# A change to a kernel

A Trainium2 kernel in raw Bass. Each change is traced through the code before it is run; then its result is given, and at the end why.

## The inputs

From the reference program:

~~~python
D_MODEL = 1024
BATCH = 1
SEQ = 512
DEPTH = 1
CHUNK = 64
RMS_EPS = 1e-6
SSD_HEADS = 16
SSD_HEAD_DIM = 64
SSD_INNER = SSD_HEADS * SSD_HEAD_DIM
SSD_GROUPS = 2
SSD_STATE = 128
CONV_K = 4
CONV_DIM = SSD_INNER + 2 * SSD_GROUPS * SSD_STATE
ATTN_HEADS = 16
ATTN_KV_HEADS = 4
ATTN_HEAD_DIM = 64
ATTN_WIDTH = ATTN_HEADS * ATTN_HEAD_DIM
KV_WIDTH = ATTN_KV_HEADS * ATTN_HEAD_DIM
WINDOW = 128
WINDOW_CHUNKS = WINDOW // CHUNK
BAND = WINDOW_CHUNKS * CHUNK
N_BRANCH = 2
IN_SPLITS = (SSD_INNER, CONV_DIM, SSD_HEADS, ATTN_WIDTH, KV_WIDTH, KV_WIDTH, N_BRANCH * D_MODEL)
IN_WIDTH = SSD_INNER + CONV_DIM + SSD_HEADS + ATTN_WIDTH + 2 * KV_WIDTH + N_BRANCH * D_MODEL
N_EXPERTS = 64
TOP_K = 6
N_ROUTE_GROUPS = 8
TOPK_GROUPS = 4
EXPERT_FF = 256
SHARED_FF = 256
ROUTE_SCALE = 2.5
kernel_name = "hybrid_ssd_swa_moe_adaln_block"
_drawn_inputs = setup_inputs
def setup_inputs(seed: int = 0) -> dict:
    key = jax.random.key(seed)
    ks = jax.random.split(key, 32)
    L, D = DEPTH, D_MODEL
    f32 = jnp.float32
    nrm = lambda k, shape, s: jax.random.normal(k, shape, f32) * s
    dt0 = jnp.exp(jax.random.uniform(ks[8], (L, SSD_HEADS), f32, np.log(1e-3), np.log(1e-1)))
    return {
        "x": nrm(ks[0], (BATCH, SEQ, D), 1.0),
        "c": nrm(ks[1], (BATCH, D), 1.0),
        "ada_w": nrm(ks[2], (L, D, 6 * D), 0.5 * D ** -0.5),
        "ada_b": nrm(ks[3], (L, 6 * D), 0.02),
        "norm1_g": 1.0 + nrm(ks[4], (L, D), 0.02),
        "w_in": nrm(ks[5], (L, D, IN_WIDTH), D ** -0.5),
        "conv_w": nrm(ks[6], (L, CONV_K, CONV_DIM), CONV_K ** -0.5),
        "conv_b": nrm(ks[7], (L, CONV_DIM), 0.02),
        "dt_bias": dt0 + jnp.log(-jnp.expm1(-dt0)),
        "a_log": jnp.log(jax.random.uniform(ks[9], (L, SSD_HEADS), f32, 1.0, 16.0)),
        "d_skip": 1.0 + nrm(ks[10], (L, SSD_HEADS), 0.1),
        "ssd_norm_g": 1.0 + nrm(ks[11], (L, SSD_INNER), 0.02),
        "attn_sinks": nrm(ks[12], (L, ATTN_HEADS), 0.5),
        "w_branch_ssd": nrm(ks[13], (L, SSD_INNER, D), SSD_INNER ** -0.5),
        "w_branch_attn": nrm(ks[14], (L, ATTN_WIDTH, D), ATTN_WIDTH ** -0.5),
        "w_out": nrm(ks[15], (L, D, D), D ** -0.5),
        "norm2_g": 1.0 + nrm(ks[16], (L, D), 0.02),
        "router_w": nrm(ks[17], (L, D, N_EXPERTS), D ** -0.5),
        "router_bias": nrm(ks[18], (L, N_EXPERTS), 0.01),
        "exp_w_gate": nrm(ks[19], (L, N_EXPERTS, D, EXPERT_FF), D ** -0.5),
        "exp_w_up": nrm(ks[20], (L, N_EXPERTS, D, EXPERT_FF), D ** -0.5),
        "exp_w_down": nrm(ks[21], (L, N_EXPERTS, EXPERT_FF, D), EXPERT_FF ** -0.5),
        "sh_w_gate": nrm(ks[22], (L, D, SHARED_FF), D ** -0.5),
        "sh_w_up": nrm(ks[23], (L, D, SHARED_FF), D ** -0.5),
        "sh_w_down": nrm(ks[24], (L, SHARED_FF, D), SHARED_FF ** -0.5),
        "final_g": 1.0 + nrm(ks[25], (D,), 0.02),
    }
def setup_inputs(seed=0):
    import zlib
    import numpy as np
    out = dict(_drawn_inputs(seed))
    spreads = {}
    factors = {'norm1_g': 3.068,
     'conv_b': 3.757,
     'ssd_norm_g': 10.93,
     'attn_sinks': 36.648,
     'final_g': 22.302,
     'd_skip': 34.236,
     'norm2_g': 3.753}
    for name, (base, spread) in spreads.items():
        noise = np.random.default_rng([zlib.crc32(name.encode()), seed]).standard_normal(out[name].shape)
        drawn = base * np.exp(spread * noise) if base else spread * noise
        out[name] = __import__('jax').numpy.asarray(drawn.astype(out[name].dtype))
    for name, factor in factors.items():
        out[name] = (out[name] * factor).astype(out[name].dtype)
    return out
~~~

## The kernel

This version passes the check below. Parts that the changes do not touch are left out, as marked.

~~~python
from contextlib import ExitStack
import concourse.bass as bass
from concourse import mybir
ALU = mybir.AluOpType
ACT = mybir.ActivationFunctionType
AX = mybir.AxisListType
F32 = mybir.dt.float32
U32 = mybir.dt.uint32
I32 = mybir.dt.int32
P = 128
SEQ = 512
D = 1024
T = SEQ // P
KC = D // P
# ... lines 15 to 20 left out
XBC = D + 2 * GROUPS * STATE
# ... lines 22 to 29 left out
OFF_XBC = D
# ... lines 31 to 39 left out
FF = 256
ROUTE_SCALE = 2.5
WB = 256
RING = 4
HALF = P // 2
SLOTS = 6
FIXED = 4
SINGLES = 20
PAIRED = SINGLES - FIXED
LAST = 6
SEQ0 = FIXED + 3 * PAIRED
KINDS = "FP" * FIXED + "SPSPSSP" * (PAIRED // 4)
BEFORE = len(KINDS)
NBLK = SEQ // HALF
NROW = SEQ * TOPK
NTAB = 2 * LAST + NROW // HALF + 2 * LAST
NONE = 65536.0
EMPTY = NBLK * NE
UNTIL_MERGED = 700
def plan():
    ranks = {"F": iter(range(FIXED)), "S": iter(range(FIXED, SINGLES)), "P": iter(range(SINGLES, SEQ0))}
    units = [[next(ranks[kind]) for _ in range(1 + (kind == "P"))] for kind in KINDS]
    used = [r for unit in units for r in unit] + list(range(SEQ0, NE))
    loads = list(range(FIXED)) + [r for r in used if r >= FIXED]
    slot, nth, refill = {}, {}, [[] for _ in units]
    for i, r in enumerate(loads):
        slot[r] = i if i < SLOTS else slot[used[i - SLOTS]]
        nth[r] = 1 + sum(slot[q] == slot[r] for q in loads[:i])
        if i >= SLOTS and r < SEQ0:
            refill[[used[i - SLOTS] in unit for unit in units].index(True)].append(r)
    return units, slot, nth, refill, loads[FIXED:SLOTS]
UNITS, SLOT, NTH, REFILL, FIRST = plan()
def hybrid_ssd_swa_moe_adaln_block(nc, a):
    w_in = a["w_in"][0].rearrange("(k p) c -> p k c", k=KC)
    w_ssd = a["w_branch_ssd"][0].rearrange("(p k) c -> p k c", k=KC)
    w_att = a["w_branch_attn"][0].rearrange("(k p) c -> p k c", k=KC)
    w_out = a["w_out"][0].rearrange("(k p) c -> p k c", k=KC)
    ada = a["ada_w"][0].rearrange("(p k) c -> p k c", k=KC)
    x_v = a["x"][0].rearrange("(t p) d -> p t d", p=P)
    blocks = [(w_in, OFF_XBC + WB * i) for i in range(XBC // WB)]
    blocks += [(w_in, OFF_Z + WB * i) for i in range(D // WB)]
    blocks += [(w_in, OFF_Q + WB * i) for i in range(D // WB)]
    blocks += [(w_in, OFF_K), (w_in, OFF_V)]
    blocks += [(w_ssd, WB * i) for i in range(D // WB)]
    for i in range(D // WB):
        blocks += [(w_in, OFF_G + WB * i), (w_in, OFF_G + D + WB * i), (w_att, WB * i)]
    blocks += [(w_out, WB * i) for i in range(D // WB)]
    BLK_Z = XBC // WB
    BLK_Q = BLK_Z + D // WB
    BLK_K = BLK_Q + D // WB
    BLK_V = BLK_K + 1
    BLK_S = BLK_V + 1
    BLK_M = BLK_S + D // WB
    BLK_OUT = BLK_M + 3 * (D // WB)
    JOB_XBC = 0
    JOB_Z = JOB_XBC + NXBC
    JOB_Q = JOB_Z + T * (D // WB)
    JOB_K = JOB_Q + PAIRS
    JOB_V = JOB_K + 2
    JOBS = JOB_V + T
    fills = iter(range(JOB_Q, JOBS))
    FILL = [[next(fills) for _ in range(2 if g in (0, 9) else 1)] for g in range(3 * T)]
    NVEC = 11
    NROWS = 5
# ... lines 104 to 109 stand in the diff
    w_up = a["exp_w_up"][0].rearrange("e (p k) f -> e p k f", k=KC)
    w_down = a["exp_w_down"][0].rearrange("e (p j) d -> e p j d", j=2)
    norm_d = nc.dram_tensor("norm_rows", [SEQ, D], F32, kind="Internal").ap()
    decay_d = nc.dram_tensor("decay_sums", [T, HEADS, P], F32, kind="Internal").ap()
    list_d = nc.dram_tensor("token_lists", [SEQ * NE, 4], F32, kind="Internal").ap()
    rows_d = nc.dram_tensor("expert_rows", [NROW, D], F32, kind="Internal").ap()
    out_v = a["out"][0].rearrange("(t p) d -> p t d", p=P)
    with ExitStack() as ctx:
        def tile(own, name, shape, dt=F32):
            return own.enter_context(nc.sbuf_tensor(name, shape, dt))
        def sem(name):
            return ctx.enter_context(nc.semaphore(name))
        h = tile(ctx, "h", [P, T, D])
        g2_row = tile(ctx, "g2_row", [P, D])
        mod2 = tile(ctx, "mod2", [P, 2, KC])
        ident = tile(ctx, "ident", [P, P])
        ones = tile(ctx, "ones", [P, P])
        tri = tile(ctx, "tri", [P, P])
        mhalf = tile(ctx, "mhalf", [P, 8])
        ps = ctx.enter_context(nc.psum_tensor("ps", [P, 8, BANK], F32))
        with ExitStack() as own:
            g1_row = tile(own, "g1_row", [P, D])
            work = tile(own, "work", [P, 3 * D])
            ring = tile(own, "ring", [P, RING, KC, WB])
            raw = tile(own, "raw", [P, NXBC, SEQ + TAPS - 1])
            n1T = tile(own, "n1T", [P, KC, SEQ])
            xbcT = tile(own, "xbcT", [P, NXBC, SEQ])
            siluz = tile(own, "siluz", [P, T, D])
            attT = tile(own, "attT", [P, PAIRS, SEQ])
            seg = tile(own, "seg", [P, HEADS, P])
            turned = tile(own, "turned", [P, PAIRS, P])
            btok = tile(own, "btok", [P, GROUPS * STATE])
            kdup = tile(own, "kdup", [P, KV, SEQ])
            v_even = tile(own, "v_even", [P, T, KV * HD])
            v_odd = tile(own, "v_odd", [P, T - 1, KV * HD])
            alibi = tile(own, "alibi", [P, PAIRS, P])
            state = tile(own, "state", [P, D])
            w_dt = tile(own, "w_dt", [P, KC, HEADS])
            vec = tile(own, "vec", [P, 64])
            cb = tile(own, "cb", [P, GROUPS, P])
            vrows = tile(own, "vrows", [5 * NXBC + 3 * KC, P])
            vcols = tile(own, "vcols", [P, 5 * NXBC + 3 * KC])
            small = tile(own, "small", [P, 144])
            dts = tile(own, "dts", [P, T, 2, HEADS])
            dtb = tile(own, "dtb", [HEADS, 4])
            sinks = tile(own, "sinks", [P, HEADS])
            sinkc = tile(own, "sinkc", [P, PAIRS])
            mx = tile(own, "mx", [P, 2, PAIRS])
            nmx = tile(own, "nmx", [P, 2, PAIRS])
            dsink = tile(own, "dsink", [P, 2, PAIRS])
            rsum = tile(own, "rsum", [P, 2, PAIRS])
            esink = tile(own, "esink", [P, 2, PAIRS])
            den = tile(own, "den", [P, 2, PAIRS])
            uss = tile(own, "uss", [P, GROUPS])
            urs = tile(own, "urs", [P, GROUPS])
        with ExitStack() as own:
            lists = tile(own, "lists", [P, NBLK * NE + 1, 4])
            gu_lo = tile(own, "gu_lo", [P, 2, 2, KC, FF])
            dn_lo = tile(own, "dn_lo", [P, 2, 2, D])
            gated = tile(own, "gated", [P, 2, FF])
            hid = tile(own, "hid", [P, FF])
            hidT = tile(own, "hidT", [P, 2, P])
            tie = tile(own, "tie", [HALF, NE])
            iota_q = tile(own, "iota_q", [HALF, NTAB])
# ... lines 174 to 229 left out
        def gu(s):
            return gu_lo[:, s - 2, :, :, :] if s in (2, 3) else gu_hi[:, s if s < 2 else s - 2, :, :, :]
# ... lines 232 to 237 left out
        n2T = gu(FIXED).rearrange("p a k f -> p (a k f)").rearrange("p (k t) -> p k t", k=KC)
        sh_gu, sh_dn = gu(FIXED + 1), dn(FIXED + 1)
# ... lines 240 to 250 left out
        blank = hn[:, T - 1, :]
        junk = gu(FIXED).rearrange("p a k f -> p (a k f)")
        fin_g = xsT[:, 0, :, :].rearrange("p k c -> p (k c)")
        widths = [KC * NE, NE, TOPK * NE, NE, RGROUPS * 8, RGROUPS * RGROUPS, RGROUPS * RGROUPS, P, RGROUPS * RGROUPS,
                  NE, NE, NE, T * RGROUPS, T * 8, T * 8, T * TOPK, T * TOPK, P, T, T * 4, T * TOPK * 4]
        routing = xsT[:, :, :, :].rearrange("p b k c -> p (b k c)")
        spans = [routing[:, sum(widths[:i]):sum(widths[:i + 1])] for i in range(len(widths))]
        r_w = spans[0].rearrange("p (k e) -> p k e", k=KC)
        r_b, biased = spans[1], spans[3]
        tmp = spans[2].rearrange("p (k e) -> p k e", k=TOPK)
        top2 = spans[4].rearrange("p (g w) -> p g w", w=8)
        cmp, eq = (spans[i].rearrange("p (g h) -> p g h", g=RGROUPS) for i in (5, 6))
        strict, iota_e = spans[7], spans[9]
        low = spans[8].rearrange("p (g h) -> p g h", g=RGROUPS)
        two_tiles, three_tiles = spans[10], spans[11]
        nth_of, place0 = spans[17], spans[18]
        entry0 = spans[19].rearrange("p (t w) -> p t w", t=T)
        parts0 = spans[20].rearrange("p (t w k) -> p t w k", t=T, w=4)
        gs, top8, indf, s6, p6 = (spans[i].rearrange("p (t w) -> p t w", t=T) for i in range(12, 17))
        w_slot = [sem(f"w_slot{i}") for i in range(RING)]
        x_in = [sem(f"x_in{t}") for t in range(T)]
        vec_in, rows_in, c_in = sem("vec_in"), sem("rows_in"), sem("c_in")
        early_in = [sem(f"early_in{i}") for i in range(KC)]
        late_in = [sem(f"late_in{i}") for i in range(4)]
        late_used = sem("late_used")
        const_step, const = sem("const_step"), sem("const")
        mean_done, root_done = sem("mean_done"), sem("root_done")
        squares, normed = sem("squares"), sem("normed")
        act_prep = sem("act_prep")
        early_done = sem("early_done")
        mod_ready, mod_done = sem("mod_ready"), sem("mod_done")
        xT_ready, n1_done = sem("xT_ready"), sem("n1_done")
        dve_step = sem("dve_step")
        dt_ready, proj_ready = sem("dt_ready"), sem("proj_ready")
        proj_read = [sem(f"proj_read{i}") for i in range(2)]
        raw_done, conv_done, xbc_done = sem("raw_done"), sem("conv_done"), sem("xbc_done")
        dt_biased, dt_act = sem("dt_biased"), sem("dt_act")
        dtT_done, dtok_ready, dtok_done = sem("dtT_done"), sem("dtok_ready"), sem("dtok_done")
        tok_ready, xtok_done, btok_done = sem("tok_ready"), sem("xtok_done"), sem("btok_done")
        ex_in, ex_done = sem("ex_in"), sem("ex_done")
        xdt_done, xdec_done, skip_done = sem("xdt_done"), sem("xdec_done"), sem("skip_done")
        summed_ready, summed_done, summed_out = sem("summed_ready"), sem("summed_done"), sem("summed_out")
        decay_in, seg_done, decay_done, m_done = sem("decay_in"), sem("seg_done"), sem("decay_done"), sem("m_done")
        y_ready, y_read, state_done = sem("y_ready"), sem("y_read"), sem("state_done")
        usq_in, usq_done, u_done = sem("usq_in"), sem("usq_done"), sem("u_done")
        uT_ready, uT_done = sem("uT_ready"), sem("uT_done")
        s_ready, s_read, nmx_done, exp_done = sem("s_ready"), sem("s_read"), sem("nmx_done"), sem("exp_done")
        prob_done, pT_ready, pT_done = sem("prob_done"), sem("pT_ready"), sem("pT_done")
        att_ready, att_done = sem("att_ready"), sem("att_done")
        late_ready, late_read = sem("late_ready"), sem("late_read")
        b_ready, b_done = sem("b_ready"), sem("b_done")
        g_ready, g_sig, g_ssd, g_read, merged_done = sem("g_ready"), sem("g_sig"), sem("g_ssd"), sem("g_read"), sem("merged_done")
        o_ready, o_read = sem("o_ready"), sem("o_read")
        rconst_step, rconst = sem("c2_step"), sem("c2")
        small_in, shared_in, fin_in = sem("small_in"), sem("shared_in"), sem("fin_in")
        rows_counted = sem("rows_counted")
        h_done, hn_done, hn_out = sem("h_done"), sem("hn_done"), sem("hn_out")
        hT_ready, n2_act, n2_dve = sem("hT_ready"), sem("n2_act"), sem("n2_dve")
        logt_ready, score_done = sem("logt_ready"), sem("score_done")
        routed, counted, ordered = sem("routed"), sem("counted"), sem("ordered")
        PLACE, OVER, MARK = range(T + 1, T + 4)
        ORDER, TABLE = range(T + 1, T + 3)
        blank_out, listed, lists_in, lists_rest = sem("blank_out"), sem("listed"), sem("lists_in"), sem("lists_rest")
        sgu_ready, sgate_done, shid_done, sht_ready, shT_done, sy_ready, sy_read = (
            sem("sgu_ready"), sem("sgate_done"), sem("shid_done"), sem("sht_ready"), sem("shT_done"), sem("sy_ready"),
# ... lines 316 to 321 stand in the diff
        scattered = [sem(f"scattered{b}") for b in range(2)]
        exT_ready, exT_act, exT_dve = sem("exT_ready"), sem("exT_act"), sem("exT_dve")
        gu_ready, gate_done, hid_done = sem("gu_ready"), sem("gate_done"), sem("hid_done")
        ht_ready, hT_done, ey_ready, ey_dve = sem("ht_ready"), sem("hidT_done"), sem("ey_ready"), sem("ey_dve")
        tail_sum, fsq_in, fin_done, stored = sem("tail_sum"), sem("fsq_in"), sem("fin_done"), sem("stored")
        block = ctx.enter_context(nc.Block())
        def block_used(n):
            if n < BLK_Z:
                return proj_ready, JOB_XBC + 2 * (n + 1)
            if n < BLK_Q:
                return proj_ready, JOB_Z + T * (n - BLK_Z + 1)
            if n < BLK_V:
                return proj_ready, JOB_Q + 2 * (n - BLK_Q + 1)
            if n < BLK_S:
                return proj_ready, JOBS
            if n < BLK_M:
                return b_ready, 2 * (n - BLK_S + 1)
            if n < BLK_OUT:
                return g_ready, 2 * (n - BLK_M + 1)
            return o_ready, T * (D // WB)
# ... lines 342 to 348 stand in the diff
        def load_turns(eng):
            eng.wait_ge(ordered, TABLE)
            return eng.value_load(turns_i[0:1, 0:1], min_val=0, max_val=4) + 1
        @block.sync
        def _(sp):
            def load_block(n):
                w, col = blocks[n]
                if n >= RING:
                    sp.wait_ge(*block_used(n - RING))
                sp.dma_start(ring[:, n % RING, :, :], w[:, :, col:col + WB]).then_inc(w_slot[n % RING], 16)
            def load_rows(part):
                ks = PARTS[part]
                for n in range(OUTER // 2):
                    w, col = blocks[n]
                    sp.dma_start(ring[:, n, ks, :], w[:, ks, col:col + WB]).then_inc(w_slot[part], 16)
            def load_chunk(k):
                for half in range(2):
                    sp.dma_start(early[k][:, :, half, :], ada[:, :, D * half + P * k:D * half + P * k + P])\
                        .then_inc(early_in[k], 16)
            load_chunk(0)
            for t in range(T):
                sp.dma_start(xn[:, t, :], x_v[:, t, :]).then_inc(x_in[t], 16)
            load_rows(0)
            load_chunk(1)
            load_rows(1)
            load_chunk(2)
            load_rows(2)
            for k in range(3, KC):
                load_chunk(k)
            load_block(OUTER // 2)
            sp.dma_start(w_dt[:, :, :], w_in[:, :, OFF_DT:OFF_DT + HEADS]).then_inc(vec_in, 16)
            for dst, src in [
                (dtb[:, 0:1], a["dt_bias"][0].rearrange("(h o) -> h o", o=1)),
                (dtb[:, 1:2], a["a_log"][0].rearrange("(h o) -> h o", o=1)),
                (ab[0], a["ada_b"][0, 3 * D:4 * D].rearrange("(p k) -> p k", k=KC)),
                (ab[1], a["ada_b"][0, 4 * D:5 * D].rearrange("(p k) -> p k", k=KC)),
                (gssd, a["ssd_norm_g"][0].rearrange("(p k) -> p k", k=KC)),
                (n2g, a["norm2_g"][0].rearrange("(p k) -> p k", k=KC)),
                (dskip, a["d_skip"][0:1, :].broadcast_to([P, HEADS])),
                (sinks[:, :], a["attn_sinks"][0:1, :].broadcast_to([P, HEADS])),
            ]:
                sp.dma_start(dst, src).then_inc(vec_in, 16)
            sp.dma_start(g1_row[:, :], a["ada_b"][0:1, 2 * D:3 * D].broadcast_to([P, D])).then_inc(vec_in, 16)
            sp.dma_start(g2_row[:, :], a["ada_b"][0:1, 5 * D:6 * D].broadcast_to([P, D])).then_inc(vec_in, 16)
            for n in range(RING, len(blocks)):
                load_block(n)
            sp.wait_ge(merged_done, KC)
            sp.dma_start(r_w[:, :, :], a["router_w"][0].rearrange("(p k) e -> p k e", k=KC)).then_inc(small_in, 16)
            sp.dma_start(r_b, a["router_bias"][0:1, :].broadcast_to([P, NE])).then_inc(small_in, 16)
            sp.dma_start(sh_gu[:, 0, :, :], a["sh_w_gate"][0].rearrange("(p k) f -> p k f", k=KC)).then_inc(shared_in, 16)
            sp.dma_start(sh_gu[:, 1, :, :], a["sh_w_up"][0].rearrange("(p k) f -> p k f", k=KC)).then_inc(shared_in, 16)
            sp.dma_start(sh_dn, a["sh_w_down"][0].rearrange("(p j) d -> p j d", j=2)).then_inc(shared_in, 16)
# ... lines 401 to 408 stand in the diff
                if e == FIXED // 2:
                    sp.wait_ge(o_ready, T * (D // WB))
                load_gu(e, e)
                load_dn(e, e)
            sp.wait_ge(ordered, ORDER)
            def expert(r):
                return sp.value_load(order[0:1, r:r + 1], min_val=0, max_val=NE - 1)
            ids = [expert(r) for r in FIRST]
            sp.wait_ge(sgu_ready, T)
            sp.wait_ge(gathered[0], 16)
            load_gu(FIXED, ids[0])
            load_dn(FIXED, ids[0])
            load_gu(FIXED + 1, ids[1])
            sp.wait_ge(sy_ready, T)
            load_dn(FIXED + 1, ids[1])
            downs = []
            for un in range(BEFORE):
                ids = [expert(r) for r in REFILL[un]]
                if ids:
                    sp.wait_ge(gu_ready, un + 1)
                    for r, e in zip(REFILL[un], ids):
                        load_gu(SLOT[r], e)
                if downs:
                    sp.wait_ge(ey_ready, un)
                    for r, e in downs:
                        load_dn(SLOT[r], e)
                downs = list(zip(REFILL[un], ids))
            count = load_turns(sp)
            with sp.Fori(0, count) as j:
                for m in range(LAST):
                    ids = [sp.value_load(table[0:1, bass.ds(j * (2 * LAST) + (2 * m + i), 1)], min_val=0,
                                         max_val=EMPTY) & (NE - 1) for i in range(2)]
                    slots = [SLOT[SEQ0 + 2 * m + i] for i in range(2)]
                    for i in range(2):
                        sp.to_reg(ids[i])
                    sp.wait_ge(gu_ready, j * LAST + (BEFORE - SLOTS // 2 + m + 1))
                    for i in range(2):
                        load_gu(slots[i], ids[i])
                    sp.wait_ge(ey_ready, j * LAST + (BEFORE - SLOTS // 2 + m + 1))
                    for i in range(2):
                        load_dn(slots[i], ids[i])
            units, each = count * LAST + BEFORE, count * (16 * LAST // 2) + 16 * BEFORE // 2
            sp.to_reg(units), sp.to_reg(each)
            sp.wait_ge(exT_act, units + 1)
            sp.wait_ge(exT_dve, units + 1)
            sp.dma_start(fin_g, a["final_g"].rearrange("(o d) -> o d", o=1).broadcast_to([P, D])).then_inc(fin_in, 16)
            for b in range(2):
                sp.wait_ge(scattered[b], each)
            sp.wait_ge(ey_ready, units)
            rows_v = rows_d.rearrange("(t p k) d -> p t (k d)", p=P, k=TOPK)
            for t in range(T):
                for part in range(3):
                    sp.dma_start(two_rows(t, part), rows_v[:, t, 2 * D * part:2 * D * part + 2 * D]).then_inc(rows_in_part(t, part)[0], 16)
            for t in range(T):
                sp.wait_ge(fin_done, t + 1)
                sp.dma_start(out_v[:, t, :], h[:, t, :]).then_inc(stored, 16)
            sp.wait_ge(stored, 16 * T)
        @block.gpsimd
        def _(pool):
            pool.memset(ident[:, :], 0.0).then_inc(const_step, 1)
            pool.memset(ones[:, :], 1.0).then_inc(const_step, 1)
            pool.memset(tri[:, :], 1.0).then_inc(const_step, 1)
            pool.memset(raw[:, :, 0:TAPS - 1], 0.0).then_inc(const_step, 1)
            pool.memset(mhalf[:, :], -0.5).then_inc(const, 1)
            pool.wait_ge(const_step, 4)
# ... lines 474 to 482 left out
            for half in range(2):
                rows = slice(64 * half, 64 * half + 64)
# ... lines 485 to 497 left out
            for half in range(2):
                rows = slice(64 * half, 64 * half + 64)
# ... lines 500 to 558 left out
            def list_tile(t, ks=range(TOPK)):
                pool.wait_ge(blank_out, 16)
                pool.wait_ge(ordered, t + 1)
                for k in ks:
# ... lines 563 to 580 left out
            pool.iota(bound[:, :], [[2 * LAST, 4]], base=2 * LAST, channel_multiplier=0,
# ... lines 582 to 588 left out
            def lower(un):
                r = UNITS[un][0]
                return r if r < FIXED else pool.value_load(order[0:1, r:r + 1], min_val=0, max_val=NE - 1)
            def from_table(j, m):
                return pool.value_load(table[0:1, bass.ds(j * (2 * LAST) + 2 * m, 1)], min_val=0, max_val=EMPTY)
# ... lines 594 to 639 left out
            with pool.Fori(0, count) as j:
                for m in range(LAST):
                    done = j * LAST + (BEFORE + m)
# ... lines 643 to 649 left out
            units, each = count * LAST + BEFORE, count * (16 * LAST // 2) + (16 * BEFORE // 2 + 16)
# ... lines 651 to 658 left out
        def _(act):
# ... lines 660 to 671 left out
            for t in range(T):
                act.wait_ge(x_in[t], 16)
                act.activation((xdt, xdec, skip, state[:, :])[t], xn[:, t, :], ACT.Square, accum_out=sq[:, t:t + 1]).then_inc(squares, 1)
            for k in range(KC):
                act.wait_ge(mod_done, k + 1)
                act.wait_ge(xT_ready, k + 1)
                act.activation(n1T[:, k, :], ps[:, OUTER, :], ACT.Identity, bias=B1[:, k:k + 1],
                               scale=A1[:, k:k + 1]).then_inc(n1_done, 1)
            act.wait_ge(vec_in, 16 * NVEC)
            for half in range(2):
                to = slice(64 * half, 64 * half + 64)
# ... lines 683 to 687 left out
            def raw_copy(j):
                act.wait_ge(proj_ready, JOB_XBC + j + 1)
                act.activation(raw[:, j, TAPS - 1:], ps[:, j if j < OUTER else j % 2, :], ACT.Copy).then_inc(raw_done, 1)
            for j in range(OUTER + 2):
# ... lines 692 to 694 left out
                if j == OUTER:
# ... lines 696 to 699 left out
            for j in range(OUTER + 2, NXBC):
                raw_copy(j)
            for i in range(D // WB):
                for t in range(T):
# ... lines 704 to 707 left out
                    if i == 0 or t < 2 and i == 1:
                        conv_silu(OUTER + T * i + t)
# ... lines 710 to 758 left out
            for c in range(NCH):
# ... lines 760 to 764 left out
                keys = slice(0, CHUNK if c == 0 else P)
# ... lines 766 to 772 left out
            for i in range(D // WB):
# ... lines 774 to 779 left out
                if i == 1:
                    act.wait_ge(late_used, NLATE)
                    act.dma_start(h[:, :, :], x_v).then_inc(x_in[0], 16)
# ... lines 783 to 834 left out
            with act.Fori(0, count) as j:
                for m in range(LAST):
                    at = j * LAST + (BEFORE + m)
# ... lines 838 to 844 left out
        def _(dve):
# ... lines 846 to 853 left out
            def modulation_sum(k):
                acc = early_acc[k % 2]
                dve.wait_ge(early_in[k], 32)
                for kk in range(KC):
                    part = early[k][:, kk, :, :].rearrange("p s c -> p (s c)")
                    if kk == 0:
                        chain(dve.tensor_scalar(acc, part, silc[:, 0:1], None, ALU.mult))
                    else:
                        ins = dve.scalar_tensor_tensor(out=acc, in0=part, scalar=silc[:, kk:kk + 1], in1=acc,
# ... lines 863 to 897 left out
            for j in range(OUTER):
# ... lines 899 to 902 left out
            dve.tensor_scalar(dtw[0], ps[0:HEADS, OUTER, :], dtb[:, 0:1], None, ALU.add).then_inc(dt_biased, 1)
# ... lines 904 to 916 left out
            for j in range(OUTER, NXBC):
# ... lines 918 to 1021 left out
            def late_out(n):
# ... lines 1023 to 1026 left out
                for half in range(2):
                    bank, cols = ps[:, 3 + 4 * half, :], slice(BANK * half, BANK * half + BANK)
# ... lines 1029 to 1062 left out
            dve.wait_ge(x_in[0], 32)
            def residual(t, half):
                cols = slice(BANK * half, BANK * half + BANK)
# ... lines 1066 to 1204 left out
            def upper_column(un):
                r = UNITS[un][-1]
# ... lines 1207 to 1209 left out
                return e + NE if len(UNITS[un]) == 1 else e
            def from_table(j, m):
                return dve.value_load(table[0:1, bass.ds(j * (2 * LAST) + (2 * m + 1), 1)], min_val=0, max_val=EMPTY)
# ... lines 1213 to 1225 left out
            chain(dve.tensor_scalar(first[:, :], ps[0:HALF, 7, 2 * NE:2 * NE + NBLK + 1], float(2 * LAST), None, ALU.add))
# ... lines 1227 to 1255 left out
            with dve.Fori(0, count) as j:
                for m in range(LAST):
                    at = j * LAST + (BEFORE + m)
                    hidden(m % 2, m % 6, at + 1)
                    turn_in((m + 1) % 2, at + 2)
                    dve.wait_ge(scattered[(m - 1) % 2], j * (16 * LAST // 2) + 16 * ((BEFORE + m - 1) // 2))
                    rows_out((m - 1) % 2, at)
                    upper((m + 3) % 6, from_table(j, m + 3))
            units = count * LAST + BEFORE
            dve.wait_ge(scattered[1], count * (16 * LAST // 2) + 16 * (BEFORE // 2 - 1))
# ... lines 1266 to 1284 left out
        def _(pe):
            def block_in(n):
                pe.wait_ge(w_slot[n % RING], 16 * (n // RING + (1 if n % RING == RING - 1 else OUTER // 2)))
                return ring[:, n % RING, :, :]
            def bank_for(n):
                pe.wait_ge(*((raw_done, n - OUTER + 1) if n < OUTER + 2 else bank_read(n - 2)))
# ... lines 1291 to 1295 left out
            def features(n, w, lo, ks=range(KC)):
                bank = bank_for(n)
                for k in ks:
# ... lines 1299 to 1301 left out
            def tokens(n, w, t, ks=range(KC)):
                bank = bank_for(n)
                for k in ks:
# ... lines 1305 to 1312 left out
            def next_tile(k):
# ... lines 1314 to 1318 left out
                for t in range(T):
                    pe.wait_ge(normed, t + 1)
                    ins = pe.transpose(ps[:, OUTER, P * t:P * t + P], xn[:, t, P * k:P * k + P], ident[:, :])
                ins.then_inc(xT_ready, 1)
            first_rows = {ks.start: part for part, ks in enumerate(PARTS)}
            next_tile(0)
            for k in range(KC):
                pe.wait_ge(n1_done, k + 1)
                for j in range(OUTER):
                    if j == OUTER // 2 and k < KC - 1:
                        next_tile(k + 1)
                    w = ring[:, j // 2, :, :]
                    if j == 0 and k in first_rows:
                        pe.wait_ge(w_slot[first_rows[k]], 16 * OUTER // 2)
# ... lines 1333 to 1337 left out
            for k in range(KC):
                ins = pe.matmul(ps[0:HEADS, OUTER, :], w_dt[:, k, :], n1T[:, k, :], start=(k == 0), stop=(k == KC - 1))
            ins.then_inc(dt_ready, 1)
            for j in range(OUTER, NXBC):
# ... lines 1342 to 1359 left out
            def fill(n, ks=range(KC)):
                if n < JOB_K:
                    m = n - JOB_Q
                    features(n, block_in(BLK_Q + m // 2), P * (m % 2), ks)
                elif n < JOB_V:
                    features(n, block_in(BLK_K), P * (n - JOB_K), ks)
                else:
                    tokens(n, block_in(BLK_V), n - JOB_V, ks)
            def turn_tile(t):
                rows = slice(P * t, P * t + P)
# ... lines 1370 to 1385 left out
            def outputs(t):
                rows = slice(P * t, P * t + P)
# ... lines 1388 to 1416 left out
            for t in range(T):
# ... lines 1418 to 1423 left out
                *front, last = FILL[3 * t + 2]
                for n in front:
                    fill(n)
                fill(last, range(KC // 2))
                turn_u(t)
                fill(last, range(KC // 2, KC))
            def qk(c):
# ... lines 1431 to 1439 left out
                for j in range(PAIRS):
                    for half in range(2):
                        rows = slice(64 * half, 64 * half + 64)
# ... lines 1443 to 1470 left out
            def ssd_branch(m, ks):
# ... lines 1472 to 1474 left out
                for k in ks:
# ... lines 1476 to 1546 left out
                    pe.wait_ge(ordered, t)
                ahead = (None, sel[:, 0, :], two_tiles, three_tiles)[t]
                if t >= 1:
                    pe.matmul(ps[:, 6, NE * t:NE * t + NE], ones[:, :], ahead, start=True, stop=False)
                pe.matmul(ps[:, 6, NE * t:NE * t + NE], strict, sel[:, t, :], start=(t == 0), stop=True)\
                    .then_inc(counted, 1)
            for t in range(T):
                out_rows(t, 0)
                out_rows(t, 1)
                if t >= 1:
                    turn_h(t - 1)
                out_rows(t, 2)
                if t >= 2:
                    positions(t - 2)
                if t >= 1:
                    router(t - 1)
                out_rows(t, 3)
            def shared_gu(t, ks=range(KC)):
                pe.wait_ge(shared_in, 48)
                if t == 2:
                    pe.wait_ge(n2_dve, T)
                if t == 3:
                    pe.wait_ge(ordered, T)
                for k in ks:
                    ins = pe.matmul(ps[:, SH_BANK[t], :], n2T[:, k, P * t:P * t + P], sh_gu[:, :, k, :],
                                    start=(k == 0), stop=(k == KC - 1))
                if k == KC - 1:
                    ins.then_inc(sgu_ready, 1)
            def shared_turn(t):
                pe.wait_ge(shid_done, t + 1)
                if t == 0:
                    pe.wait_ge(n2_act, T)
                else:
                    pe.wait_ge(shT_done, t)
                for j in range(2):
                    ins = pe.transpose(ps[:, 4, P * j:P * j + P], sh_hid[:, t, :].rearrange("p (f j) -> p j f", j=2)[:, j, :],
                                       ident[:, :])
                ins.then_inc(sht_ready, 1)
            def shared_down(t):
                pe.wait_ge(shT_done, t + 1)
                if t == 0:
                    pe.wait_ge(o_read, 2 * T)
                    pe.wait_ge(upper_done, 2)
                elif t == 1:
                    pe.wait_ge(shid_done, T)
                else:
                    pe.wait_ge(sy_read, t - 1)
                for j in range(2):
                    for half in range(2):
                        ins = pe.matmul(ps[:, (2, 5)[t % 2] + half, :], sh_hidT[:, t % 2, j, :],
                                        sh_dn[:, j, BANK * half:BANK * half + BANK], start=(j == 0), stop=(j == 1))
                ins.then_inc(sy_ready, 1)
            def list_of_first():
                pe.wait_ge(list0_in, 1)
                pe.wait_ge(o_read, 2 * T)
                for t in range(T):
                    ins = pe.matmul(ps[:, 3, 0:4], taken[:, t, :], entry0[:, t, :], start=(t == 0), stop=(t == T - 1))
                ins.then_inc(list0_ready, 1)
            def turn_in(b, landed):
                pe.wait_ge(gathered[b], landed)
                for k in range(KC):
                    ins = pe.transpose(ps[:, k // 4, P * (k % 4):P * (k % 4) + P],
                                       xs[:, b, :].rearrange("p (f k) -> p k f", k=KC)[:, k, :], ident[:, :])
                ins.then_inc(exT_ready, 1)
# ... lines 1611 to 1618 stand in the diff
                ins.then_inc(gu_ready, 1)
            def down(slots):
                for jj in range(2):
                    for half in range(2):
                        for rows, s in parts(slots):
                            ins = pe.matmul(ps[rows, 5 + half, :], hidT[:, jj, rows],
                                            dn(s)[:, jj, BANK * half:BANK * half + BANK], start=(jj == 0), stop=(jj == 1))
                ins.then_inc(ey_ready, 1)
            def hidden_T(ready):
                pe.wait_ge(hid_done, ready)
                for jj in range(2):
                    ins = pe.transpose(ps[:, 4, P * jj:P * jj + P], hid[:, :].rearrange("p (f j) -> p j f", j=2)[:, jj, :],
                                       ident[:, :])
                ins.then_inc(ht_ready, 1)
            shared_gu(0)
            turn_h(T - 1)
            positions(T - 2)
            shared_gu(1, range(2))
            router(T - 1)
            shared_gu(1, range(2, KC))
            shared_gu(2, range(1))
            positions(T - 1)
            pe.wait_ge(score_done, T)
            for i, tokens_in in enumerate((three_tiles, sel[:, T - 1, :])):
                ins = pe.matmul(ps[:, 7, 0:NE], ones[:, :], tokens_in, start=(i == 0), stop=(i == 1))
            ins.then_inc(rows_counted, 1)
            shared_gu(2, range(1, 6))
            list_of_first()
            shared_gu(2, range(6, KC))
            shared_turn(0)
            pe.wait_ge(routed, PLACE)
            pe.matmul(ps[0:1, 7, NE:2 * NE], ecol[:, 0:1], place, start=True, stop=True).then_inc(counted, 1)
            shared_gu(3)
            pe.wait_ge(shid_done, 2)
            turn_in(0, 16)
            pe.wait_ge(routed, OVER)
            sums_over = ps[0:HALF, 7, 2 * NE:2 * NE + NBLK + 1]
            pe.matmul(sums_over, strict[0:HALF, 0:HALF], excess[:, :], start=True, stop=False)
            for b in range(1, NBLK + 1):
                ins = pe.matmul(sums_over[:, b:], ones[0:HALF, 0:HALF], excess[:, b - 1:b].broadcast_to([HALF, NBLK + 1 - b]),
                                start=False, stop=(b == NBLK))
            ins.then_inc(counted, 1)
            shared_turn(1)
            shared_down(0)
            shared_turn(2)
            shared_down(1)
            shared_turn(3)
            pe.wait_ge(routed, MARK)
            for b in range(NBLK):
                ins = pe.matmul(ps[0:1, 7, 3 * NE:3 * NE + NTAB], ecol[:, b:b + 1], mark[:, b, :],
                                start=(b == 0), stop=(b == NBLK - 1))
            ins.then_inc(counted, 1)
            shared_down(2)
            shared_down(3)
            pe.wait_ge(sy_read, 3)
            for un in range(BEFORE):
                for r in UNITS[un]:
                    pe.wait_ge(gu_in[SLOT[r]], 32 * NTH[r])
                pe.wait_ge(exT_act, un + 1)
# ... lines 1678 to 1684 stand in the diff
                    if un >= 2:
                        pe.wait_ge(ey_dve, un - 1)
                    else:
                        pe.wait_ge(sy_read, T)
                    for r in UNITS[un - 1]:
                        pe.wait_ge(dn_in[SLOT[r]], 16 * NTH[r])
                    down([SLOT[r] for r in UNITS[un - 1]])
                hidden_T(un + 1)
            pairs = [[SEQ0 + 2 * m + i for i in range(2)] for m in range(LAST)]
            previous = [UNITS[BEFORE - 1]] + pairs[:LAST - 1]
            count = load_turns(pe)
            with pe.Fori(0, count) as j:
                for m in range(LAST):
                    at = j * LAST + (BEFORE + m)
                    for r in pairs[m]:
                        pe.wait_ge(gu_in[SLOT[r]], j * (32 * 2 * LAST // SLOTS) + 32 * NTH[r])
# ... lines 1701 to 1707 stand in the diff
                    for r in previous[m]:
                        pe.wait_ge(dn_in[SLOT[r]], j * (16 * 2 * LAST // SLOTS) + 16 * NTH[r])
                    down([SLOT[r] for r in previous[m]])
                    hidden_T(at + 1)
            units = count * LAST + BEFORE
            pe.wait_ge(hT_done, units)
            pe.wait_ge(ey_dve, units - 1)
            for r in pairs[LAST - 1]:
                pe.wait_ge(dn_in[SLOT[r]], count * (16 * 2 * LAST // SLOTS) + 16 * (NTH[r] - 2 * LAST // SLOTS))
            down([SLOT[r] for r in pairs[LAST - 1]])
            pe.to_reg(units)
            pe.wait_ge(exT_act, units + 1)
            pe.wait_ge(exT_dve, units + 1)
            pe.wait_ge(ey_dve, units)
            for t in range(T):
                for part in range(2):
                    pe.wait_ge(*rows_in_part(t, part))
                    for k in range(2):
                        for half in range(2):
                            ins = pe.matmul(ps[:, 2 * t + half, :], ident[:, :],
                                            two_rows(t, part)[:, D * k + BANK * half:D * k + BANK * half + BANK],
                                            start=(part == 0 and k == 0), stop=(part == 1 and k == 1))
                ins.then_inc(tail_sum, 1)
INPUTS = ["x", "c", "ada_w", "ada_b", "norm1_g", "w_in", "conv_w", "conv_b", "dt_bias", "a_log", "d_skip",
          "ssd_norm_g", "attn_sinks", "w_branch_ssd", "w_branch_attn", "w_out", "norm2_g", "router_w",
          "router_bias", "exp_w_gate", "exp_w_up", "exp_w_down", "sh_w_gate", "sh_w_up", "sh_w_down", "final_g"]
def kernel(**inputs):
    import numpy as np
    import concourse.bacc as bacc
    from concourse.bass_utils import run_bass_kernel_spmd
    nc = bacc.Bacc("TRN2", target_bir_lowering=False, num_devices=1)
    arrays, a = {}, {}
    for name in INPUTS:
        array = np.ascontiguousarray(inputs[name])
        arrays[f"in_{name}_dram"] = array
        a[name] = nc.dram_tensor(f"in_{name}_dram", array.shape, mybir.dt.from_np(array.dtype), kind="ExternalInput").ap()
    a["out"] = nc.dram_tensor("out_0_dram", (1, SEQ, D), F32, kind="ExternalOutput").ap()
    hybrid_ssd_swa_moe_adaln_block(nc, a)
    r = run_bass_kernel_spmd(nc, [arrays], core_ids=[0])
    return r.results[0]["out_0_dram"]
~~~

## The check

Each version is built for the chip and then run in the instruction-level simulator with its race detector on. The run must end, and the outputs must be finite and agree with the reference within bounds. A version can fail by a data race, a semaphore race, a deadlock, NaN or inf, wrong values, a read of memory that it has not written, or a refusal by the build. The simulator fills memory that was never written with NaN and refuses most reads of bytes that still belong to an earlier tile.

## Change 1, to the kernel above

~~~diff
--- before.py
+++ after.py
@@ -104,6 +104,7 @@
     OUTER = 6
     PARTS = [slice(0, 1), slice(1, 3), slice(3, KC)]
     NLATE = 4 * KC
+    HALVES = (slice(0, KC // 2), slice(KC // 2, KC))
     LATE_ORDER = (1, 2, 0, 3)
     LATE_AT = ((0, 2), (1, 0), (1, 2), (2, 0))
     w_gate = a["exp_w_gate"][0].rearrange("e (p k) f -> e p k f", k=KC)
@@ -316,6 +317,7 @@
             sem("sy_read"))
         list0_in, list0_ready = sem("list0_in"), sem("list0_ready")
         gu_in = [sem(f"gu_in{s}") for s in range(SLOTS)]
+        rows_of = early_in[SLOTS:] + [sem(f"rows_of{t}") for t in range(KC - SLOTS, T)]
         dn_in = [sem(f"dn_in{s}") for s in range(SLOTS)]
         meta_done, upper_done = sem("meta_done"), sem("upper_done")
         gathered = [sem(f"gathered{b}") for b in range(2)]
@@ -342,7 +344,14 @@
         def two_rows(t, part):
             return flat(dn(t)) if part == 2 else gu(t)[:, part, :, :].rearrange("p k f -> p (k f)")
         def rows_in_part(t, part):
-            return (x_in[t], 48 if t == 0 else 32) if part == 2 else (early_in[2 * t + part], 48)
+            if part == 0:
+                return rows_of[t], 48 if t < KC - SLOTS else 16
+            if part == 1:
+                last = len(blocks) - 1 - (len(blocks) - 1 - t) % RING
+                return w_slot[t], 16 * (last // RING + (1 if t == RING - 1 else OUTER // 2)) + 16
+            return x_in[t], 48 if t == 0 else 32
+        def rest_in(s, loads):
+            return early_in[s], loads + 32
         def entry(half, v):
             rows = slice(HALF * half, HALF * half + HALF)
             return lists[rows, v, :] if isinstance(v, int) else lists[rows, bass.ds(v, 1), :].rearrange("p o w -> p (o w)")
@@ -401,8 +410,9 @@
             def which(src, e):
                 return src[e] if isinstance(e, int) else src[bass.ds(e, 1)].rearrange("o p k f -> (o p) k f")
             def load_gu(s, e):
-                sp.dma_start(gu(s)[:, 0, :, :], which(w_gate, e)).then_inc(gu_in[s], 16)
-                sp.dma_start(gu(s)[:, 1, :, :], which(w_up, e)).then_inc(gu_in[s], 16)
+                for ks, landed in zip(HALVES, (gu_in[s], early_in[s])):
+                    sp.dma_start(gu(s)[:, 0, ks, :], which(w_gate, e)[:, ks, :]).then_inc(landed, 16)
+                    sp.dma_start(gu(s)[:, 1, ks, :], which(w_up, e)[:, ks, :]).then_inc(landed, 16)
             def load_dn(s, e):
                 sp.dma_start(dn(s)[:, :, :], which(w_down, e)).then_inc(dn_in[s], 16)
             for e in range(FIXED):
@@ -1611,8 +1621,11 @@
             def parts(slots):
                 return [(slice(0, P), slots[0])] if len(slots) == 1 else \
                     [(slice(HALF * i, HALF * i + HALF), s) for i, s in enumerate(slots)]
-            def gate_up(b, slots):
+            def gate_up(b, slots, loads):
                 for k in range(KC):
+                    if k == KC // 2:
+                        for s, seen in zip(slots, loads):
+                            pe.wait_ge(*rest_in(s, seen))
                     for rows, s in parts(slots):
                         ins = pe.matmul(ps[rows, 2 + b, :], xsT[:, b, k, rows], gu(s)[:, :, k, :],
                                         start=(k == 0), stop=(k == KC - 1))
@@ -1678,7 +1691,7 @@
                 pe.wait_ge(exT_dve, un + 1)
                 if un >= 2:
                     pe.wait_ge(hid_done, un - 1)
-                gate_up(un % 2, [SLOT[r] for r in UNITS[un]])
+                gate_up(un % 2, [SLOT[r] for r in UNITS[un]], [32 * NTH[r] for r in UNITS[un]])
                 turn_in((un + 1) % 2, 16 * ((un + 1) // 2 + 1))
                 if un >= 1:
                     pe.wait_ge(hT_done, un)
@@ -1701,7 +1714,8 @@
                     pe.wait_ge(exT_act, at + 1)
                     pe.wait_ge(exT_dve, at + 1)
                     pe.wait_ge(hid_done, at - 1)
-                    gate_up(m % 2, [SLOT[r] for r in pairs[m]])
+                    gate_up(m % 2, [SLOT[r] for r in pairs[m]],
+                            [j * (32 * 2 * LAST // SLOTS) + 32 * NTH[r] for r in pairs[m]])
                     turn_in((m + 1) % 2, j * (16 * LAST // 2) + 16 * ((BEFORE + m + 1) // 2 + 1))
                     pe.wait_ge(hT_done, at)
                     pe.wait_ge(ey_dve, at - 1)
~~~

### Trace

1. Hunks in order.
 - H1 adds `HALVES`, k slices 0..3 and 4..7 (KC = 8).
 - H2 adds `rows_of`: `early_in[6:]` plus new semaphores `rows_of2` and `rows_of3`.
 - H3 moves the tail row waits: part 0 to `rows_of[t]`, part 1 to `w_slot[t]`; part 2 keeps `x_in[t]`. It adds `rest_in`.
 - H4 splits each gate/up load into four DMAs: low k on `gu_in[s]`, high k on `early_in[s]`.
 - H5 adds a PE wait on `early_in[s]` before k = 4 in `gate_up`.
 - H6 and H7 pass the expected counts, static and in the `Fori`.

2. H1/H2 names. `OUTER`, `KC` and `blocks` live in the enclosing function. `early_in` is created before `gu_in`, so `early_in[SLOTS:]` has two members, and `range(KC - SLOTS, T)` is 2, 3: four in all, one per tile. Is there space for two semaphores? Tallying the printed `sem(...)` calls gives somewhat over 150, and the Trainium skill gives 256 per NeuronCore. What the builder reserves is not shown, but two more leave a wide gap.

3. H3, part 0. `load_chunk(k)` increments `early_in[k]` by 32 for every k from 0 to 7. `early_in[6]` and `[7]` get no expert load, because `load_gu` uses s in 0..5. The row DMA takes them from 32 to 48, which matches `48 if t < KC - SLOTS`. The new ones go 0 to 16. The increment and the wait both go through `rows_in_part`, so they name the same semaphore.

4. H3, part 1: is the base of `w_slot[t]` right? Blocks: 6 (XBC = 1536) + 4 + 4 + 2 + 4 + 12 + 4 = 36, indices 0..35.
 - For t = 0: last = 35 - 35 % 4 = 32. For t = 3: last = 35. In every case last // 4 = 8.
 - Real increments for slot 0: `load_rows(0)` issues three DMAs on `w_slot[0]`, 48; blocks 4, 8, ..., 32 add eight times 16, 128. The total is 176.
 - The formula gives 16 * (8 + 3) = 176, then + 16 = 192. Slots 1 and 2 match.
 - Slot 3: block 3 gives 16, blocks 7..35 give 128, total 144 = 16 * (8 + 1), then 160.

 The row DMA is the only one that can bring the count to the awaited value.

5. Could that late increment race an earlier `block_in` wait on `w_slot`? SP runs `sp.wait_ge(o_ready, T * (D // WB))` before loading expert 2, and that count comes from PE work after the last block was taken. The row DMAs come later still, behind `sp.wait_ge(ey_ready, units)`. That is ordered.

6. H4 shapes. The destination `gu(s)[:, 0, ks, :]` is [128, 4, 256] and the source slice has the same shape; both halves together cover k 0..7 of gate and of up. The k and f elements of one partition are contiguous in the source, 4 KiB per run. `which(...)` with a register returns a three-dimensional view, and a constant slice on k changes a static offset and a count. SBUF size is unchanged. No dim but the first steps partitions.

7. H4 counts on `gu_in`. Formerly gate and up gave 16 each, 32 per load; now gate-low and up-low give 16 each, again 32. So `32 * NTH[r]` still means every low half up to that load. Two DMAs share one semaphore, but the wait is for the sum of both, which is the full count the Trainium skill asks for.

8. H4 counts on `early_in[s]`, s < 6: base 32 from `load_chunk`, then 32 per load. `rest_in` returns `loads + 32`. Load 1 is complete at 64, load 2 at 96; the wait for rank r is 32 * NTH[r] + 32. The counts match.

9. Question: can the increments of load n + 1 fill the wait for load n? Units start F0, (20,21), F1, (22,23). Loads 0..3 take slots 0..3, and ranks 20 and 21 take slots 4 and 5. Rank 22 takes slot 0 and rank 23 slot 4, both with NTH 2. Rank 22 is in `REFILL[0]`, issued after `sp.wait_ge(gu_ready, 1)`. `gu_ready` is put on the last matmul of `gate_up`, k = 7, behind the new `rest_in` wait in the same PE stream, so both DMAs of load 1 have landed by then. The order holds for slot 4 too, by `REFILL[1]` and `gu_ready` 2.

10. Question: can an expert load increment `early_in[s]` while DVE still waits for 32 there? DVE waits in `modulation_sum`, which feeds `mod_done`; ACT waits for that before `n1_done`, and PE needs `n1_done` for the projections. SP reaches the expert loads only after `sp.wait_ge(merged_done, KC)`. The omitted lines may hold other uses of `early_in`; none is printed, so nothing is claimed of them.

11. H5, first trip. Unit 0 waits `gu_in[0]` 32, runs k = 0..3 on the low half, then waits `early_in[0]` 64 and runs k = 4..7. For a pair, both slots are waited before either k = 4 matmul. The wait falls inside an accumulation group, and `start`/`stop` are unchanged. It blocks PE on a DMA only, and SP has issued all four DMAs of that load before its next wait. In the first loads slot 5 likewise has its four DMAs before `sp.wait_ge(sy_ready, T)`. No cycle arises.

12. H7, loop. 12 ranks over 6 slots give two loads per slot per trip, so j * 64 is the step for both `gu_in` and `early_in`. On trip 0 the count is 32 * NTH + 32; on trip 1 it is 64 more. SP gates the load for step m with `gu_ready` at j * 6 + 36 - 3 + m + 1: three units, six ranks, earlier, exactly the slot's previous owner. PE passes `j * ... + 32 * NTH[r]`, a register expression of the form already used for `gu_in`; `rest_in` adds a constant, as `at + 1` does.

13. Last trip and tail. SP loads exactly the units PE consumes, so no high half stays in flight. Row DMAs overwrite `gu(t)` parts 0 and 1 after `ey_ready` reaches `units`, hence after every gate/up matmul. The final PE loop waits `rows_in_part(t, part)` for parts 0 and 1, with the values of steps 3 and 4.

14. Other readers of the expert weights: the shared weights in `gu(5)` use `shared_in`, and `n2T` in `gu(4)` is computed on chip. Of the printed lines only `gate_up` consumes expert gate/up data, so no reader is left behind with only the low-half wait.

15. Weighing. No fault follows from the printed lines. The riskiest access is the PE read of k = 4..7, no longer covered by `gu_in`; `pe.wait_ge(*rest_in(s, seen))` closes it with the right base of 32. What remains are omitted uses of the reused semaphores and builder limits on registers. The forecast is a pass.

Verdict before the run: it passes the check (chance of passing: 89 in 100).

### Result

The version passed the check. It also gave the right result on a Trainium2 chip.

## Why change 1 passed

A near version failed with a semaphore race:

~~~text
SemaphoreRace: SP (I-165) increments semaphore 100:w_slot0 from 176 to 192 and is not ordered after PE (I-8664)'s wait for it >= 176, which can be met by SP (I-150) (incremented it to 176) and also by this update: on hardware the wait may pass after either.
~~~

From that version to this one:

~~~diff
--- before.py
+++ after.py
@@ -318,5 +318,5 @@
         list0_in, list0_ready = sem("list0_in"), sem("list0_ready")
         gu_in = [sem(f"gu_in{s}") for s in range(SLOTS)]
-        gu_rest = w_slot + [sem(f"gu_rest{s}") for s in range(RING, SLOTS)]
+        rows_of = early_in[SLOTS:] + [sem(f"rows_of{t}") for t in range(KC - SLOTS, T)]
         dn_in = [sem(f"dn_in{s}") for s in range(SLOTS)]
         meta_done, upper_done = sem("meta_done"), sem("upper_done")
@@ -345,9 +345,12 @@
             return flat(dn(t)) if part == 2 else gu(t)[:, part, :, :].rearrange("p k f -> p (k f)")
         def rows_in_part(t, part):
-            return (x_in[t], 48 if t == 0 else 32) if part == 2 else (early_in[2 * t + part], 48)
+            if part == 0:
+                return rows_of[t], 48 if t < KC - SLOTS else 16
+            if part == 1:
+                last = len(blocks) - 1 - (len(blocks) - 1 - t) % RING
+                return w_slot[t], 16 * (last // RING + (1 if t == RING - 1 else OUTER // 2)) + 16
+            return x_in[t], 48 if t == 0 else 32
         def rest_in(s, loads):
-            last = len(blocks) - 1 - (len(blocks) - 1 - s) % RING
-            ring_used = 16 * (last // RING + (1 if s == RING - 1 else OUTER // 2)) if s < RING else 0
-            return gu_rest[s], loads + ring_used
+            return early_in[s], loads + 32
         def entry(half, v):
             rows = slice(HALF * half, HALF * half + HALF)
@@ -408,5 +411,5 @@
                 return src[e] if isinstance(e, int) else src[bass.ds(e, 1)].rearrange("o p k f -> (o p) k f")
             def load_gu(s, e):
-                for ks, landed in zip(HALVES, (gu_in[s], gu_rest[s])):
+                for ks, landed in zip(HALVES, (gu_in[s], early_in[s])):
                     sp.dma_start(gu(s)[:, 0, ks, :], which(w_gate, e)[:, ks, :]).then_inc(landed, 16)
                     sp.dma_start(gu(s)[:, 1, ks, :], which(w_up, e)[:, ks, :]).then_inc(landed, 16)
~~~

The easiest place to break was reusing an old semaphore for the high-half loads. A `wait_ge` for DMA completions is safe only if every increment that it does not count is ordered after the wait or after the increments that it counts; the message reports a breach of that rule. The Trainium skill's DMA page warns likewise that two DMAs in flight on one semaphore can fill each other's count.

The near version put the high half of slots 0 to 3 on `w_slot`. SP issues experts 0 and 1 after `sp.wait_ge(merged_done, KC)` but before `sp.wait_ge(o_ready, T * (D // WB))`, which stands at `e == FIXED // 2`. PE could therefore still be waiting for `w_out` block 32 at `w_slot[0] >= 176`. The raise from 176 to 192 (I-165, likely expert 0's first high-half DMA) was unordered with that wait; I-150 is likely block 32's load.

Here `load_gu` zips `HALVES` with `(gu_in[s], early_in[s])`. The only earlier printed wait there is for 32, in `modulation_sum`, long upstream of `merged_done`. `rest_in` adds that 32. `w_slot[t]` now rises again only for the final row loads, after `o_ready` and `ey_ready`, so PE's last ring waits, for 176 on slots 0 to 2 and 144 on slot 3, have passed. PE's wait before `k == KC // 2` covers the later slices.

The trace in hindsight. The forecast was right. Steps 5, 8 and 10 decided it: `w_slot` rises only behind `o_ready`, and `early_in` is quiet at 32. The 36 blocks, 176 and 192 of step 4 recount.

Step 2 is wrong to place `KC` in the enclosing function: `KC = D // P` stands at module level, where it is visible all the same. Its "wide gap" is not supported either. The printed `sem(...)` calls come to 156 with the two new ones, and the message numbers `w_slot0`, the first one made, 100. If the numbers rise one by one from there, they end at 255 and leave no gap.

Step 12 is false in "three units, six ranks, earlier, exactly the slot's previous owner". On trip 0 units 33, 34 and 35 are S, S, P, four ranks. At m = 0 the previous owner is unit 32, while the gate, `gu_ready` 34, covers unit 33; it is later than needed and safe.

Step 10 rests partly on left-out lines between `modulation_sum` and `mod_done`. The result settles its doubt about hidden uses of `early_in` and the register and semaphore limits for this build.

To carry over. When a DMA completion is moved onto a semaphore from an earlier phase, find that semaphore's last wait and check that the issuing queue waits for something after it, or for the increments that it counts, before the first new increment; adding the old total to the new wait does not protect the old one.
